# A change to a kernel

A Trainium2 kernel in raw Bass. Each change is traced through the code before it is run; then its result is given, and at the end why.

## The inputs

From the reference program:

~~~python
D_MODEL = 1024
BATCH = 1
SEQ = 1024
DEPTH = 1
H_R = 8
N_R = 64
C_R = H_R * N_R
DECAY_LORA = 64
AAA_LORA = 64
GATE_LORA = 128
RW_SIZES = (C_R, C_R, C_R, DECAY_LORA, AAA_LORA, GATE_LORA)
RW_COLS = sum(RW_SIZES)
LNX_EPS = 64e-5
H_M = 4
DK_M = 64
DV_M = 128
C_MQK = H_M * DK_M
C_MV = H_M * DV_M
ML_SIZES = (C_MQK, C_MQK, C_MV, C_MV, H_M, H_M)
ML_COLS = sum(ML_SIZES)
QK_CONV = 4
CHUNK = 64
GATE_CAP = 15.0
N_IN = RW_COLS + ML_COLS
D_MIX = C_R + C_MV
D_FF = 2816
FFN_CONV = 3
NORM_EPS = 1e-6
_first_inputs = first_inputs
_narrow_inputs = first_inputs
D_RNN = 1024
RNN_BLOCKS = 8
RNN_BLOCK_W = D_RNN // RNN_BLOCKS
CONV_W = 4
LRU_C = 8.0
N_HEADS = 8
QK_NOPE = 128
QK_ROPE = 64
QK_DIM = QK_NOPE + QK_ROPE
V_DIM = 128
Q_LORA = 256
KV_LORA = 256
ROPE_THETA = 10000.0
Q_BLOCK = 128
N_GROUPS = 8
EXPERTS_PER_GROUP = 8
N_EXPERTS = N_GROUPS * EXPERTS_PER_GROUP
TOP_K = 2
D_EXPERT = 256
MOE_BLOCK = 128
EPS = 1e-6
_drawn_inputs = setup_inputs
def setup_inputs(seed=0):
    out = dict(first_inputs(seed))
    for name, value in second_inputs(seed + 1).items():
        if name != "x":
            out[name + "_2"] = value
    return out
def setup_inputs(seed=0):
    import zlib
    import numpy as np
    out = dict(_drawn_inputs(seed))
    spreads = {}
    factors = {'conv_b_2': 7.234,
     'lru_ba_2': 64.0,
     'lru_bx_2': 64.0,
     'q_norm_g_2': 8.0,
     'kv_norm_g_2': 8.0,
     'qk_norm_q_g_2': 8.0,
     'qk_norm_k_g_2': 8.0,
     'router_bg_2': 64.0,
     'router_be_2': 64.0,
     'lru_wa_2': 4.461,
     'norm2_g_2': 4.715}
    for name, (base, spread) in spreads.items():
        noise = np.random.default_rng([zlib.crc32(name.encode()), seed]).standard_normal(out[name].shape)
        drawn = base * np.exp(spread * noise) if base else spread * noise
        out[name] = __import__('jax').numpy.asarray(drawn.astype(out[name].dtype))
    for name, factor in factors.items():
        out[name] = (out[name] * factor).astype(out[name].dtype)
    return out
~~~

## The kernel

This version passes the check below. Parts that the changes do not touch are left out, as marked.

~~~python
import math
from contextlib import ExitStack
import numpy as np
import concourse.bass as bass
from concourse import mybir
F32 = mybir.dt.float32
F32R = mybir.dt.float32r
I32 = mybir.dt.int32
U32 = mybir.dt.uint32
ALU = mybir.AluOpType
ACT = mybir.ActivationFunctionType
AX = mybir.AxisListType
P = 128
SEQ = 1024
HALF = 512
DM = 1024
DT = DM // P
# ... lines 18 to 23 left out
    def sem(name):
        held.append(nc.alloc_semaphore(f"{prefix}_{name}"))
        return held[-1]
# ... lines 27 to 34 left out
def split_matmuls(pe, out, w_hi, w_lo, x_hi, x_lo, first, last):
    pe.matmul(out, w_hi, x_hi, start=first, stop=False)
    pe.matmul(out, w_hi, x_lo, start=False, stop=False)
    return pe.matmul(out, w_lo, x_hi, start=False, stop=last)
# ... lines 39 to 47 left out
    at, table = 0, {}
# ... lines 49 to 58 left out
    at, table = 0, {}
# ... lines 60 to 65 left out
CONST, NCONST = _const_table()
# ... lines 67 to 126 left out
    kpe = w2[:, 2560:2624]
# ... lines 128 to 151 left out
        self.eng, self.sem, self.n = eng, sem, 0
# ... lines 153 to 156 left out
    def settle(self):
        self.eng.wait_ge(self.sem, self.n)
    def link(self, ins):
        self(ins)
        self.settle()
def mlstm_stage(nc, proj, rows_src, dec_src, y_out, V, C):
    NH, DK, NC, LC, W = 4, 64, 4, 256, P + 1
# ... lines 164 to 168 left out
    with ExitStack() as ctx:
        sb = lambda n, s, d=F32: ctx.enter_context(nc.sbuf_tensor(f"ml_{n}", s, d))
        sem = stage_semaphores(nc, ctx, "ml")
        qk, vT, o_sig = sb("qk", [P, 4, SEQ]), sb("vT", [P, 4, SEQ]), sb("o_sig", [P, NH, SEQ])
        neg_m, e1 = sb("neg_m", [P, NH, SEQ]), sb("e1", [P, 2, SEQ])
        rows, cols = sb("rows", [3 * NH, SEQ]), sb("cols", [P, DT, 3, NH])
        dec = sb("dec", [P, 2, NC])
        qs = sb("qs", [P, 2, SEQ])
# ... lines 177 to 185 left out
        score = ctx.enter_context(nc.psum_tensor("ml_score", [P, 2, 512], F32))
        num = ctx.enter_context(nc.psum_tensor("ml_num", [P, 2, 512], F32))
        tr = ctx.enter_context(nc.psum_tensor("ml_tr", [P, 2, 512], F32))
# ... lines 189 to 194 left out
        gc_ready, cols_ready, ones_set, arg_ready, exp_done, score_ready, prod_done = (
            sem(n) for n in ("gc_ready", "cols_ready", "ones_set", "arg_ready", "exp_done", "score_ready", "prod_done"))
# ... lines 197 to 200 left out
        stored = [sem(f"stored{i}") for i in range(2)]
# ... lines 202 to 481 left out
        sb = lambda n, s, d=F32: ctx.enter_context(nc.sbuf_tensor(f"rs_{n}", s, d))
        sem = stage_semaphores(nc, ctx, "rs")
# ... lines 484 to 495 left out
        S, S_new = sb("S", [P, 4, CH]), sb("S_new", [P, 4, CH])
# ... lines 497 to 508 left out
        stored = [sem("stored")]
# ... lines 510 to 521 left out
        rows = (slice(0, 64), slice(64, 128))
# ... lines 523 to 544 left out
            def store(b):
                sp.wait_ge(yo_ready, b + 1)
                sp.dma_start(cols(cat[0:4], 2 * CH, b), yo[:, :, :, :].rearrange("p m c t -> p m (c t)")).then_inc(stored[0], 16)
# ... lines 548 to 904 left out
def norm_dense_stage(nc, name, src, w, order, gain, eps_col, V, C, out, make_side, inner=None):
    KT, NH = DT, 2
    NT = len(order)
    ones, ident = C[:, CONST["ones"]:CONST["ones"] + P], C[:, CONST["ident"]:CONST["ident"] + P]
    with ExitStack() as ctx:
        sb = lambda n, s, d=F32: ctx.enter_context(nc.sbuf_tensor(f"{name}_{n}", s, d))
        sem = stage_semaphores(nc, ctx, name)
        READY = 0 if inner is None else 2
        if inner is None:
            x_hi, x_lo = sb("x_hi", [P, KT, SEQ], F32R), sb("x_lo", [P, KT, SEQ], F32R)
            x_part = lambda t, k, h: t[:, k, h * HALF:(h + 1) * HALF]
            w_raw = sb("w_raw", [P, 2, KT * P])
            w_hi, w_lo = sb("w_hi", [P, 3, KT * P], F32R), sb("w_lo", [P, 3, KT * P], F32R)
        else:
            inner_rows, have = inner
            late_hi, late_lo = (have["early"][:, i, :, :].rearrange("p k (a c) -> p (k a) c", a=2) for i in range(2))
            x_hi, x_lo = (have["x_hi"], late_hi), (have["x_lo"], late_lo)
            x_part = lambda t, k, h: t[h][:, k, :]
            w_raw, w_hi, w_lo = have["w_raw"], have["w_hi"], have["w_lo"]
# ... lines 924 to 931 left out
        w_loaded = [sem(f"w_loaded{i}") for i in range(2)]
        stored = [sem(f"stored{i}") for i in range(2)]
        x_split, x_hi_done, w_hi_done, w_lo_done, acc_ready, acc_free, sq_ready, sum_ready, ss_ready, rms_ready, inv_ready, diag_ready = (
# ... lines 935 to 1007 left out
        def _(pe):
            def products(j, h, k):
                ks = slice(k * P, (k + 1) * P)
# ... lines 1011 to 1142 left out
def feed_stage(nc, cat, xT, w_out, w_up, w_down, x1, x2, next_w, early, kept, V, C):
# ... lines 1144 to 1155 left out
    with ExitStack() as ctx:
        sb = lambda n, s, d=F32: ctx.enter_context(nc.sbuf_tensor(f"ff_{n}", s, d))
        sem = stage_semaphores(nc, ctx, "ff")
        x_hi, x_lo, w_raw, w_hi, w_lo, sums, gains_2, gain_sq = (
# ... lines 1160 to 1179 left out
        w_loaded, aux_loaded, x_loaded, stored, x1_stored = (
            [sem(f"{n}{i}") for i in range(2)] for n in ("w_loaded", "aux_loaded", "x_loaded", "stored", "x1_stored"))
        c_hi_done, c_split, w_hi_done, w_lo_done, acc_ready, acc_free, part_done = (
# ... lines 1183 to 1190 left out
        ones, ident = C[:, CONST["ones"]:CONST["ones"] + P], C[:, CONST["ident"]:CONST["ident"] + P]
# ... lines 1192 to 1303 left out
        def _(pe):
            def out_products(n, h, k):
                ks, hs = slice(k * P, (k + 1) * P), slice(h * HALF, (h + 1) * HALF)
                return split_matmuls(pe, acc[:, (2 * n + h) % 4, :], w_hi[:, n % 3, ks], w_lo[:, n % 3, ks], c_hi(k)[:, hs], c_lo(k)[:, hs],
                                     k == K_ORDER[0], k == K_ORDER[-1])
            def up_products(f, t, k):
                j, q, ks = first_unit["up", f] + t, first_job["up", f] + t, slice(k * P, (k + 1) * P)
# ... lines 1311 to 1326 left out
            for f in range(2):
# ... lines 1328 to 1351 left out
                for n in range(DT):
                    q = first_job["down", f] + n
                    pe.wait_ge(acc_free, q - 3)
                    for k in range(KF):
# ... lines 1356 to 1361 left out
                        ks = slice(kc * P, (kc + 1) * P)
# ... lines 1363 to 1527 left out
class RwkvSide(Side):
# ... lines 1529 to 1559 left out
    CONV, GATE_AT, CAP, NH, LC = range(22, 26), 5, 15.0, 4, 256
# ... lines 1561 to 1571 left out
        return None if self.mix_of(i) is None and i not in self.CONV else self.pre[:, 3:]
# ... lines 1573 to 1576 left out
        self.o_buf, self.kept, self.stored = o_buf, kept, stored
# ... lines 1578 to 1600 left out
    def tensor(self, pe, i):
        nc, aux = self.nc, self.aux
        ones = self.C[:, CONST["head_ones"]:CONST["head_ones"] + P]
# ... lines 1604 to 1713 left out
        ts = nc.vector.tensor_scalar
        self.st = st = Steps(dve, self.steps)
# ... lines 1716 to 1730 left out
        nc, st, pre, (cv0, cv1) = self.nc, self.st, self.pre, self.conv
# ... lines 1732 to 1745 left out
        nc, st = self.nc, self.st
        tt, ts, stt, scan = nc.vector.tensor_tensor, nc.vector.tensor_scalar, nc.vector.scalar_tensor_tensor, nc.vector.tensor_tensor_scan
# ... lines 1748 to 1767 left out
        nc, st, V, aux, acc_free = self.nc, self.st, self.V, self.aux, self.acc_free
# ... lines 1769 to 1771 left out
        tt, ts, stt = nc.vector.tensor_tensor, nc.vector.tensor_scalar, nc.vector.scalar_tensor_tensor
# ... lines 1773 to 1841 left out
        tt = nc.gpsimd.tensor_tensor
# ... lines 1843 to 1874 left out
class LruSide(Side):
# ... lines 1876 to 1883 left out
        self.sp_, self.m8, self.m16, self.p8 = sb("sp", [P, 4, DT]), sb("m8", [P, DT]), sb("m16", [P, DT]), sb("p8", [P, DT])
# ... lines 1885 to 1888 left out
        self.pos, self.ang, self.kpe, self.kps = sb("pos", [P, SEQ], I32), sb("ang", [P, SEQ]), sb("kpe", [P, SEQ]), sb("kps", [P, SEQ])
# ... lines 1890 to 1893 left out
        n, at = divmod(i - step, 4)
# ... lines 1895 to 1905 left out
        self.kept, self.stored = kept, stored
    def sync_last(self, sp):
        n = self.kept.index(self.kpe_at)
        sp.wait_ge(self.stored[n % 2], 16 * (n // 2 + 1))
        rows = self.proj[20]
# ... lines 1911 to 1963 left out
        self.st = st = Steps(dve, self.steps)
        tt, ts, stt = nc.vector.tensor_tensor, nc.vector.tensor_scalar, nc.vector.scalar_tensor_tensor
# ... lines 1966 to 1969 left out
        nc, sp_, st = self.nc, self.sp_, self.st
        tt, ts, stt = nc.vector.tensor_tensor, nc.vector.tensor_scalar, nc.vector.scalar_tensor_tensor
# ... lines 1972 to 1983 left out
        st.link(stt(out=sp_[:, 1, :], in0=sp_[:, 3, :], scalar=2.0, in1=sp_[:, 0, :], op0=ALU.mult, op1=ALU.add))
# ... lines 1985 to 1994 left out
        nc, st, pre, cv = self.nc, self.st, self.pre, self.cv
        col = lambda name, j=0: self.V[:, VEC[name] + j:VEC[name] + j + 1]
        tt, ts, stt = nc.vector.tensor_tensor, nc.vector.tensor_scalar, nc.vector.scalar_tensor_tensor
# ... lines 1998 to 2040 left out
        nc, st, ang, t1, t2 = self.nc, self.st, self.ang[:, :], self.cv[:, 0, :], self.cv[:, 1, :]
        ts = nc.vector.tensor_scalar
# ... lines 2043 to 2050 left out
        nc, st, ang, t1, t2 = self.nc, self.st, self.ang[:, :], self.cv[:, 0, :], self.cv[:, 1, :]
        ts, stt = nc.vector.tensor_scalar, nc.vector.scalar_tensor_tensor
# ... lines 2053 to 2055 left out
        st.link(stt(out=t1, in0=ang, scalar=-1.0, in1=ang, op0=ALU.mult, op1=ALU.max))
        ts(t2, t1, -1.0, self.TWO_PI / 4, ALU.mult, ALU.add).then_inc(self.ang_ready, 1)
    def rotations(self, dve):
        nc, st, V, t1, t2 = self.nc, self.st, self.V, self.cv[:, 0, :], self.cv[:, 1, :]
        col = lambda name: V[:, VEC[name]:VEC[name] + 1]
        sin, cos = self.xc[:, :], self.pre[:, 0:SEQ]
        tt, ts, stt = nc.vector.tensor_tensor, nc.vector.tensor_scalar, nc.vector.scalar_tensor_tensor
# ... lines 2063 to 2066 left out
        tt(self.ig[:, :], sin, col("qg_s").to_broadcast([P, SEQ]), ALU.mult).then_inc(self.trig_done, 1)
        dve.wait_ge(self.kpe_loaded, 80)
        st(stt(out=t1, in0=self.kpe[:, :], scalar=col("kg_r"), in1=cos, op0=ALU.mult, op1=ALU.mult))
        st(stt(out=t2, in0=self.kps[:, :], scalar=col("kg_s"), in1=sin, op0=ALU.mult, op1=ALU.mult))
        st.settle()
# ... lines 2072 to 2087 left out
def next_place(nc):
    return -(-nc.sbuf_base // 32) * 32
def latent_attention_stage(nc, proj, latents, w_q, w_kv, trig, out, first_w, hg, ahead, places, V, C):
    H, QD, KT, NQ, LAT = 8, 192, 2, SEQ // P, 256
    WT = KT * P
    col = lambda name, j=0: V[:, VEC[name] + j:VEC[name] + j + 1]
    ones = C[:, CONST["ones"]:CONST["ones"] + P]
# ... lines 2095 to 2097 left out
    with ExitStack() as ctx:
        sb = lambda n, s, d=F32: ctx.enter_context(nc.sbuf_tensor(f"at_{n}", s, d))
        over = lambda n, place, s, d=F32: nc.alloc_sbuf_tensor_at(f"at_{n}", s, d, offset=place)
        sem = stage_semaphores(nc, ctx, "at")
# ... lines 2102 to 2121 stand in the diff
        score = ctx.enter_context(nc.psum_tensor("at_score", [P, 2, 1024], F32))
        tr = ctx.enter_context(nc.psum_tensor("at_tr", [P, 2, 512], F32))
        ob = ctx.enter_context(nc.psum_tensor("at_ob", [P, 512], F32))
        pb = ctx.enter_context(nc.psum_tensor("at_pb", [P, 512], F32))
        x_loaded, w_loaded, wv_loaded = ([sem(f"{n}{i}") for i in range(k)] for n, k in (("x_loaded", 4), ("w_loaded", 2), ("wv_loaded", 2)))
        kpe_loaded, krot_loaded, trig_loaded, swapped = (sem(n) for n in ("kpe_loaded", "krot_loaded", "trig_loaded", "swapped"))
        x_hi_done, x_split, x_squared, w_hi_done, w_lo_done, wv_hi_done, wv_lo_done, kpe_squared = (
            sem(n) for n in ("x_hi_done", "x_split", "x_squared", "w_hi_done", "w_lo_done", "wv_hi_done", "wv_lo_done", "kpe_squared"))
        q_made, k_made, r_made, v_made, s_made = (sem(n) for n in ("q_made", "k_made", "r_made", "v_made", "s_made"))
        q_evicted, k_evicted, r_evicted, q_squared, k_squared, r_squared, s_read, v_copied = (
            sem(n) for n in ("q_evicted", "k_evicted", "r_evicted", "q_squared", "k_squared", "r_squared", "s_read", "v_copied"))
        q_lat_ready, kv_lat_ready, kv_sum_ready, kpe_sum_ready, kv_rms_ready, kv_inv_ready, kv_root_ready, q_eps_ready, key_mean_ready = (
            sem(n) for n in ("q_lat_ready", "kv_lat_ready", "kv_sum_ready", "kpe_sum_ready", "kv_rms_ready", "kv_inv_ready", "kv_root_ready",
                             "q_eps_ready", "key_mean_ready"))
        sq_added, sums_ready, mean_ready, roots_ready, rotated, k_ready, scales_ready, logs_ready, steps = (
# ... lines 2137 to 2142 stand in the diff
            for b in range(NQ):
                trs.append(trs[-1] + b // 4 + 1)
# ... lines 2145 to 2148 left out
        fs = lambda f: slice(f * HALF, (f + 1) * HALF)
        tiles_of = lambda g: 3 if g % 2 == 0 else 2
        q_bank = lambda g, f: score[:, 0, fs(f)] if g == 0 else pb[:, :]
        r_bank = lambda p, f: score[:, 1, fs(f)] if p == 0 else pb[:, :]
        k_bank = lambda g, f: tr[:, f, :] if g == 0 else pb[:, :]
        sum_bank = lambda g: ob[:, 0:NQ] if g == 0 else pb[:, 0:NQ]
        v_bank = lambda j: score[:, 1, 0:HALF] if j < NQ and j % 2 else pb[:, :]
        every = [(h, b) for h in range(H) for b in range(NQ)]
        late_v, j = {}, NQ
        for h in range(H // 2 - 1):
            for at in (((0, 0), (0, 1)) if h % 2 == 0 else ()) + ((3, 1), (4, 0)):
                if j < 2 * NQ:
                    late_v[h, at[0], at[1]] = j
                    j += 1
        @block.sync
        def _(sp):
# ... lines 2165 to 2184 stand in the diff
            sp.dma_start(wv_raw[:, 0, :, :], w_kv[H:H + 4].rearrange("t p c -> p t c")).then_inc(wv_loaded[0], 16)
            sp.dma_start(kpe[:, :], proj[20]).then_inc(kpe_loaded, 16)
            sp.dma_start(krot[:, :], trig[2]).then_inc(krot_loaded, 16)
            sp.dma_start(cos_q[:, :], trig[0]).then_inc(trig_loaded, 16)
# ... lines 2189 to 2191 left out
            sp.dma_start(wv_raw[:, 1, :, :], w_kv[H + 4:2 * H].rearrange("t p c -> p t c")).then_inc(wv_loaded[1], 16)
            for h in range(H):
                if h + 2 < H:
                    head_weights(h + 2)
# ... lines 2196 to 2221 stand in the diff
            def low_latent(k):
                dve.wait_ge(x_hi_done, k + 1)
                stt(out=x_lo[:, k, :], in0=x_raw[:, k, :], scalar=V[:, gains[k]:gains[k] + 1], in1=x_hi[:, k, :], op0=ALU.mult,
                    op1=ALU.subtract).then_inc(x_split, 1)
            def add_rotary(g):
                rows = slice(64 * (g % 2), 64 * (g % 2) + 64)
                dve.wait_ge(q_squared, 2 * g + 2)
                dve.wait_ge(r_squared, 2 * (g // 2) + 2)
                tt(q_sq[rows, :], q_sq[rows, :], qr_sq[rows, :], ALU.add).then_inc(sq_added, 1)
            def key_sums(g, f):
                dve.wait_ge(s_made, 2 * g + f + 1)
                stt(out=k_sq[:, fs(f)], in0=k_bank(g, f), scalar=1.0 / QD, in1=key_mean[:, fs(f)], op0=ALU.mult, op1=ALU.add).then_inc(s_read, 1)
            def query_mean(g):
                dve.wait_ge(sums_ready, g + 1)
                stt(out=q_mean[:, :], in0=sum_bank(g), scalar=1.0 / QD, in1=q_eps[:, :], op0=ALU.mult, op1=ALU.add).then_inc(mean_ready, 1)
            def rotate_cos(p):
# ... lines 2238 to 2259 stand in the diff
                if g >= 2:
                    dve.wait_ge(prob_ready, NQ * (g - 1))
                st(ts(neg_scale[:, u, :], q_inv[:, :], -(QD ** -0.5), None, ALU.mult))
                st(ts(q_scale[:, u, :], q_inv[:, :], QD ** -0.5, None, ALU.mult))
                st.settle()
                dve.sem_inc(scales_ready, 1)
            def maximum(h, b):
                n = NQ * h + b
                u, w = n % 2, (b + 1) * P
                dve.wait_ge(score_ready, n + 1)
# ... lines 2270 to 2273 left out
            def normalise(h, b):
                n = NQ * h + b
                u, w = n % 2, (b + 1) * P
                dve.wait_ge(prob_ready, n + 1)
                st.link(nc.vector.reciprocal(rinv[:, n:n + 1], total[:, n:n + 1]))
                ts(pr[:, u, 0:w], pr[:, u, 0:w], rinv[:, n:n + 1], None, ALU.mult).then_inc(norm_ready, 1)
# ... lines 2280 to 2289 stand in the diff
            low_values(0)
            dve.wait_ge(q_lat_ready, 1)
            st.link(ts(q_eps[:, :], pb[:, 0:NQ], 1.0 / LAT, 1e-6, ALU.mult, ALU.add))
# ... lines 2293 to 2298 left out
            dve.wait_ge(kpe_sum_ready, 1)
            st(ts(kpe_mean, score[:, 1, :], 1.0 / QD, 1e-6, ALU.mult, ALU.add))
# ... lines 2301 to 2319 stand in the diff
                g = h + 1
                if n >= 3:
# ... lines 2322 to 2325 left out
                if g == H:
# ... lines 2327 to 2330 left out
                if b == 3:
                    key_sums(g, 1)
                    query_mean(g)
                    if g % 2 == 0:
# ... lines 2335 to 2350 stand in the diff
        @block.scalar
# ... lines 2352 to 2359 stand in the diff
            def high_latent(k):
                act.wait_ge(x_loaded[k], 16)
                nc.scalar.activation(x_hi[:, k, :], x_raw[:, k, :], ACT.Copy, scale=V[:, gains[k]:gains[k] + 1]).then_inc(x_hi_done, 1)
            def square_latent(k):
                nc.scalar.activation(x_sq[:, k, :], x_raw[:, k, :], ACT.Square).then_inc(x_squared, 1)
            def take_query(g, f):
# ... lines 2366 to 2368 left out
                if g >= 2:
                    act.wait_ge(score_ready, NQ * (g - 1))
                nc.scalar.activation(q_sq[:, fs(f)], q_bank(g, f), ACT.Square).then_inc(q_squared, 1)
                nc.scalar.activation(q_g[:, g % 2, fs(f)], q_bank(g, f), ACT.Copy, scale=col("qg_n")).then_inc(q_evicted, 1)
            def take_key(g, f):
                act.wait_ge(k_made, 2 * g + f + 1)
                if g:
                    act.wait_ge(k_ready, 2 * g - 1 + f)
                if g >= 2:
                    act.wait_ge(score_ready, NQ * (g - 1))
                nc.scalar.activation(k_sq[:, fs(f)], k_bank(g, f), ACT.Square).then_inc(k_squared, 1)
                nc.scalar.activation(k_g[:, g % 2, fs(f)], k_bank(g, f), ACT.Copy, scale=col("kg_n")).then_inc(k_evicted, 1)
            def take_rotary(p, f):
# ... lines 2382 to 2391 stand in the diff
                nc.scalar.activation(v_tok[:, 4 * i:4 * i + 4, t * P:(t + 1) * P], v_bank(j).rearrange("p (h d) -> p h d", h=4), ACT.Copy,
                                     scale=kv_inv[:, t:t + 1]).then_inc(v_copied, 1)
            def logarithms(g):
                act.wait_ge(s_read, 2 * g + 2)
                nc.scalar.activation(k_sq[:, :], k_sq[:, :], ACT.Ln).then_inc(logs_ready, 1)
                act.wait_ge(mean_ready, g + 1)
                nc.scalar.activation(q_root[:, :], q_mean[:, :], ACT.Ln).then_inc(logs_ready, 1)
            def rates(g):
                act.wait_ge(logs_ready, 2 * g + 2)
                nc.scalar.activation(k_sq[:, :], k_sq[:, :], ACT.Exp, scale=-0.5).then_inc(roots_ready, 1)
# ... lines 2402 to 2404 left out
            def probs(h, b):
                n = NQ * h + b
# ... lines 2407 to 2412 left out
            def copies(h, b):
                n = NQ * h + b
                for k in range(b // 4 + 1):
# ... lines 2416 to 2419 left out
                    nc.scalar.copy(prT[:, n % 2, k * 512:k * 512 + w], tr[:, (trs[n] + k) % 2, 0:w]).then_inc(tr_copied, 1)
            high_weights(0)
# ... lines 2422 to 2430 left out
            nc.scalar.activation(kpe_sq[:, :], kpe[:, :], ACT.Square).then_inc(kpe_squared, 1)
# ... lines 2432 to 2439 left out
            nc.scalar.activation(kv_rms[:, :], ob[:, 0:NQ], ACT.Sqrt, bias=eps, scale=1.0 / LAT).then_inc(kv_rms_ready, 1)
            act.wait_ge(kv_inv_ready, 1)
            for j in range(NQ // 2):
# ... lines 2443 to 2452 stand in the diff
            for n, (h, b) in enumerate(every):
                g = h + 1
                if b == 7 and g + 1 < H:
                    take_key(g + 1, 0)
                probs(h, b)
                if b == 0 and g < H:
                    take_key(g, 1)
                if b == 1 and g < H and g % 2 == 0:
                    take_rotary(g // 2, 1)
                if b == 2 and g < H:
# ... lines 2463 to 2465 left out
                if b == 5 and g < H:
                    rates(g)
                if b == 0 and g < H and g % 2 == 0:
                    take_rotary(g // 2, 0)
                if b == 1 and g < H:
                    take_query(g, 0)
                if (h, b, 0) in late_v:
# ... lines 2473 to 2482 stand in the diff
                    nc.scalar.copy(to_split[m][2], to_split[m][1]).then_inc(ahead_hi, 1)
            copies(*every[-1])
        @block.tensor
        def _(pe):
# ... lines 2487 to 2490 left out
            def query(g, f):
                if g:
                    take_bank(lambda: pe.wait_ge(q_evicted, 2 * g + f + 1))
# ... lines 2494 to 2500 stand in the diff
                if p:
                    take_bank(lambda: pe.wait_ge(r_evicted, 2 * p + f + 1))
# ... lines 2503 to 2509 stand in the diff
                if g:
                    take_bank(lambda: pe.wait_ge(k_evicted, 2 * g + f + 1))
# ... lines 2512 to 2518 stand in the diff
                i, t = divmod(j, NQ)
                if i == 0:
                    if j >= 2:
                        pe.wait_ge(v_copied, j - 1)
                    if j == NQ - 1:
                        last[0] = lambda: pe.wait_ge(v_copied, NQ)
                else:
                    take_bank(lambda: pe.wait_ge(v_copied, j + 1))
                pe.wait_ge(wv_lo_done, i + 1)
                for k in range(KT):
                    at, ks = slice(t * P, (t + 1) * P), slice(k * P, (k + 1) * P)
                    mm = split_matmuls(pe, v_bank(j), x_hi[:, KT + k, at], x_lo[:, KT + k, at], wv_hi[:, i, :, ks], wv_lo[:, i, :, ks],
                                       k == 0, k == KT - 1)
                mm.then_inc(v_made, 1)
            def key_sums(g, f):
# ... lines 2534 to 2536 left out
                pe.matmul(k_bank(g, f), ones, k_sq[:, fs(f)], start=True, stop=True).then_inc(s_made, 1)
            def query_sums(g):
# ... lines 2539 to 2543 left out
                for t in range(NQ):
                    mm = pe.matmul(sum_bank(g)[:, t:t + 1], q_sq[:, t * P:(t + 1) * P], ones[:, 0:1], start=True, stop=True, skip_group_check=True)
                mm.then_inc(sums_ready, 1)
            def latent_columns(s, bank):
                for t in range(NQ):
                    for k in range(KT):
                        mm = pe.matmul(bank[:, t:t + 1], x_sq[:, KT * s + k, t * P:(t + 1) * P], ones[:, 0:1], start=k == 0, stop=k == KT - 1,
                                       skip_group_check=True)
                return mm
            def scores(h, b):
                n = NQ * h + b
                u, hu = n % 2, h % 2
                if b % 4 == 0:
# ... lines 2557 to 2570 stand in the diff
                pe.wait_ge(norm_ready, n + 1)
                for k in range(b // 4 + 1):
# ... lines 2573 to 2578 left out
            def values(h, b):
                n = NQ * h + b
                pe.wait_ge(tr_copied, trs[n + 1])
                if b == 0:
                    pe.wait_ge(v_copied, NQ * (h // 4 + 1))
                if n >= 1:
                    pe.wait_ge(ob_copied, n)
                else:
                    pe.wait_ge(mean_ready, 1)
                o = ob[:, 0:P]
# ... lines 2589 to 2593 left out
            pe.wait_ge(w_lo_done, 1)
            for k in range(KT):
                pe.wait_ge(x_split, k + 1)
# ... lines 2597 to 2603 stand in the diff
            latent_columns(0, pb).then_inc(q_lat_ready, 1)
            pe.wait_ge(x_split, 2 * KT)
# ... lines 2606 to 2608 left out
            latent_columns(1, ob).then_inc(kv_lat_ready, 1)
            pe.wait_ge(q_evicted, 2)
            pe.wait_ge(q_squared, 2)
            for f in range(2):
                for k in range(KT):
                    mm = pe.matmul(score[:, 0, fs(f)], ones, x_sq[:, KT + k, fs(f)], start=k == 0, stop=k == KT - 1)
            mm.then_inc(kv_sum_ready, 1)
            pe.wait_ge(r_evicted, 2)
            pe.wait_ge(r_squared, 2)
            pe.wait_ge(kpe_squared, 1)
            for f in range(2):
                mm = pe.matmul(score[:, 1, fs(f)], ones[0:64, :], kpe_sq[0:64, fs(f)], start=True, stop=True)
# ... lines 2621 to 2624 left out
            for j in range(1, NQ // 2):
# ... lines 2626 to 2629 left out
            for j in range(NQ // 2, NQ):
# ... lines 2631 to 2634 left out
            for n, (h, b) in enumerate(every):
                g = h + 1
                if n == 0:
                    pe.wait_ge(v_copied, NQ)
# ... lines 2639 to 2669 left out
def merge_stage(nc, hg, att, x2, f_rows, proj, w, br_a, h1, router, router_b, w13, ew2, ahead, wide, at, wa, wb, wa_loaded, wb_loaded, xb, gathered, u_tok, table,
                tok_id, y_id, gates, blk_expert, V, C):
    NT, KT, READY = 3 * DT, DT, 2
    with ExitStack() as ctx:
        sb = lambda n, s, d=F32: ctx.enter_context(nc.sbuf_tensor(f"mr_{n}", s, d))
        sem = stage_semaphores(nc, ctx, "mr")
        tiles = lambda t: t[:, :].rearrange("p (k c) -> p k c", c=SEQ)
        w_raw, w_front, _, a_hi = ahead
# ... lines 2678 to 2682 left out
        w_hi = [w_front[:, 0, :], w_front[:, 1, :], w_back[:, 0, :]]
        w_lo = [w_back[:, 1 + s, :] for s in range(3)]
# ... lines 2685 to 2721 left out
        w_loaded = [sem(f"w_loaded{i}") for i in range(2)]
        aux_loaded = [sem(f"aux_loaded{i}") for i in range(2)]
        br_loaded = [sem(f"br_loaded{i}") for i in range(2)]
        stored = [sem(f"stored{i}") for i in range(2)]
        ut_stored = [sem(f"ut_stored{i}") for i in range(2)]
        x_hi_done, x_split, b_hi_done, b_split, m_ready, m_hi_done, m_split, w_hi_done, w_lo_done, acc_ready, acc_free, sig_ready, h1_stored = (
# ... lines 2728 to 2738 left out
        ones = C[:, CONST["ones"]:CONST["ones"] + P]
# ... lines 2740 to 2836 left out
        def _(pe):
            def products(i, h, k):
                hi, lo = (b_hi, b_lo) if i // DT == 1 else (a_hi, a_lo)
                ks, hs = slice(k * P, (k + 1) * P), slice(h * HALF, (h + 1) * HALF)
# ... lines 2841 to 2906 left out
        def _(dve):
# ... lines 2908 to 3017 left out
            over = lambda a: a.unsqueeze(1).to_broadcast([P, DT, 64])
# ... lines 3019 to 3100 left out
        sb = lambda n, s, d=F32: ctx.enter_context(nc.sbuf_tensor(f"ex_{n}", s, d))
        sem = stage_semaphores(nc, ctx, "ex")
# ... lines 3103 to 3110 left out
        stored = [sem(f"stored{i}") for i in range(2)]
# ... lines 3112 to 3301 left out
def program(nc, a, out):
# ... lines 3303 to 3315 left out
    with ExitStack() as ctx:
        V = ctx.enter_context(nc.sbuf_tensor("vecs_sb", [P, NVEC], F32))
        C = ctx.enter_context(nc.sbuf_tensor("consts_sb", [P, NCONST], F32))
# ... lines 3319 to 3343 left out
        wide, at = {}, {}
# ... lines 3345 to 3350 left out
        xb = ctx.enter_context(nc.sbuf_tensor("ex_xb", [P, 2, DM], F32))
# ... lines 3352 to 3379 left out
~~~

## The check

Each version is built for the chip and then run in the instruction-level simulator with its race detector on. The run must end, and the outputs must be finite and agree with the reference within bounds. A version can fail by a data race, a semaphore race, a deadlock, NaN or inf, wrong values, a read of memory that it has not written, or a refusal by the build. The simulator fills memory that was never written with NaN and refuses most reads of bytes that still belong to an earlier tile.

## Change 1, to the kernel above

~~~diff
--- before.py
+++ after.py
@@ -2102,20 +2102,27 @@
         x_hi, x_lo = (over(n, places["a_hi"] + 4 * i * 4 * SEQ, [P, 4, SEQ], F32R) for i, n in enumerate(("x_hi", "x_lo")))
         wv_hi, wv_lo = (over(n, places["w"] + i * 8 * SEQ, [P, 2, 4, WT], F32R) for i, n in enumerate(("wv_hi", "wv_lo")))
         wv_raw = over("wv_raw", places["xb"], [P, 2, 4, WT])
-        w_raw, w_hi, w_lo = sb("w_raw", [P, 2, 3, WT]), sb("w_hi", [P, 2, 3, WT], F32R), sb("w_lo", [P, 2, 3, WT], F32R)
+        w_raw, w_hi, w_lo = sb("w_raw", [P, 5, WT]), sb("w_hi", [P, 5, WT], F32R), sb("w_lo", [P, 5, WT], F32R)
+        w_at = lambda g: slice(0, 3) if g % 2 == 0 else slice(3, 5)
         v_place = next_place(nc)
         v_tok = sb("v_tok", [P, H, SEQ])
         x_sq = over("x_sq", v_place + 4 * 4 * SEQ, [P, 4, SEQ])
-        q_g, k_g, k_r, qrot = (sb(n, [P, 2, SEQ]) for n in ("q_g", "k_g", "k_r", "qrot"))
-        q_sq, k_sq, qr_sq, qs = (sb(n, [P, SEQ]) for n in ("q_sq", "k_sq", "qr_sq", "qs"))
+        q_g, k_g = (sb(n, [P, 2, SEQ]) for n in ("q_g", "k_g"))
+        rot_w = sb("rot_w", [P, 2, SEQ], F32R)
+        kr_hi = [over("kr_hi0", places["xb"], [P, SEQ], F32R), sb("kr_hi1", [P, SEQ], F32R)]
+        kr_lo = [sb(f"kr_lo{u}", [P, SEQ], F32R) for u in range(2)]
+        q_sq, k_sq, qr_sq, qrot = (sb(n, [P, SEQ]) for n in ("q_sq", "k_sq", "qr_sq", "qrot"))
+        qs_place = next_place(nc)
+        qs = sb("qs", [P, SEQ])
+        rot_lo = over("rot_lo", qs_place, [P, SEQ], F32R)
         cos_q, sin_q, krot, key_mean = (sb(n, [P, SEQ]) for n in ("cos_q", "sin_q", "krot", "key_mean"))
         pr_place = next_place(nc)
         pr, prT = sb("pr", [P, 2, SEQ]), sb("prT", [P, 2, SEQ])
         x_raw = over("x_raw", pr_place, [P, 4, SEQ])
         kpe_mean, kv_mean, kv_root = pr[:, 0, :], pr[:, 1, :], prT[:, 0, :]
         o_place = next_place(nc)
-        o_sb = sb("o_sb", [P, 2, SEQ])
-        kpe, kpe_sq = (over(n, o_place + 4 * i * SEQ, [P, SEQ]) for i, n in enumerate(("kpe", "kpe_sq")))
+        o_sb = sb("o_sb", [P, 2, HALF])
+        kpe, kpe_sq = over("kpe", o_place, [P, SEQ]), k_sq
         q_eps, kv_rms, kv_inv, q_mean, q_root, q_inv = (sb(n, [P, NQ]) for n in ("q_eps", "kv_rms", "kv_inv", "q_mean", "q_root", "q_inv"))
         q_scale, neg_scale = sb("q_scale", [P, 2, NQ]), sb("neg_scale", [P, 2, NQ])
         mx, bias, total, rinv = (sb(n, [P, 64]) for n in ("mx", "bias", "total", "rinv"))
@@ -2137,6 +2144,8 @@
             sem(n) for n in ("sq_added", "sums_ready", "mean_ready", "roots_ready", "rotated", "k_ready", "scales_ready", "logs_ready", "steps"))
         score_ready, bias_ready, prob_ready, norm_ready, tr_ready, tr_copied, ob_ready, ob_copied = (
             sem(n) for n in ("score_ready", "bias_ready", "prob_ready", "norm_ready", "tr_ready", "tr_copied", "ob_ready", "ob_copied"))
+        rot_hi_done, rot_lo_done, rot_loaded, shared_ready, kr_hi_done = (
+            sem(n) for n in ("rot_hi_done", "rot_lo_done", "rot_loaded", "shared_ready", "kr_hi_done"))
         stored = [sem(f"stored{i}") for i in range(2)]
         trs = [0]
         for h in range(H):
@@ -2165,20 +2174,21 @@
             def head_weights(g):
                 if g >= 2:
                     sp.wait_ge(w_lo_done, g - 1)
-                sp.dma_start(w_raw[:, g % 2, 0, :], w_q[g]).then_inc(w_loaded[g % 2], 16)
+                i = 3 * (g % 2)
+                sp.dma_start(w_raw[:, i, :], w_q[g]).then_inc(w_loaded[g % 2], 16)
                 if g % 2 == 0:
-                    sp.dma_start(w_raw[:, 0, 2, :], w_q[H + g // 2]).then_inc(w_loaded[0], 16)
-                sp.dma_start(w_raw[:, g % 2, 1, :], w_kv[g]).then_inc(w_loaded[g % 2], 16)
-            def store(h):
-                sp.wait_ge(ob_copied, NQ * (h + 1))
-                sp.dma_start(out[h], o_sb[:, h % 2, :]).then_inc(stored[h % 2], 16)
+                    sp.dma_start(w_raw[:, 2, :], w_q[H + g // 2]).then_inc(w_loaded[0], 16)
+                sp.dma_start(w_raw[:, i + 1, :], w_kv[g]).then_inc(w_loaded[g % 2], 16)
+            def store(h, f):
+                sp.wait_ge(ob_copied, NQ * h + NQ // 2 * (f + 1))
+                sp.dma_start(out[h][:, fs(f)], o_sb[:, f, :]).then_inc(stored[f], 16)
             def swap(p):
                 sp.wait_ge(r_evicted, 2 * p + 2)
                 if p:
-                    sp.wait_ge(rotated, p)
+                    sp.wait_ge(rot_loaded, 32 * p)
                 for r in range(0, P, 64):
-                    sp.dma_start(qs[r:r + 32, :], qrot[r + 32:r + 64, p % 2, :]).then_inc(swapped, 16)
-                    sp.dma_start(qs[r + 32:r + 64, :], qrot[r:r + 32, p % 2, :]).then_inc(swapped, 16)
+                    sp.dma_start(qs[r:r + 32, :], qrot[r + 32:r + 64, :]).then_inc(swapped, 16)
+                    sp.dma_start(qs[r + 32:r + 64, :], qrot[r:r + 32, :]).then_inc(swapped, 16)
             head_weights(0)
             for k in range(KT, 2 * KT):
                 sp.dma_start(x_raw[:, k, :], latents[k]).then_inc(x_loaded[k], 16)
@@ -2196,26 +2206,34 @@
                 if h % 2 and h + 1 < H:
                     swap((h + 1) // 2)
                 if h:
-                    store(h - 1)
+                    store(h - 1, 1)
+                if h + 1 < H:
+                    store(h, 0)
                 if h == H - 1:
                     sp.wait_ge(v_copied, 2 * NQ)
                     for n, (at, raw_at, _) in enumerate(to_split):
                         sp.dma_start(raw_at, at).then_inc(ahead_loaded[n], 16)
-            store(H - 1)
-            for u in range(2):
-                sp.wait_ge(stored[u], 16 * H // 2)
+            for f in range(2):
+                store(H - 1, f)
+            for f in range(2):
+                sp.wait_ge(stored[f], 16 * H)
         @block.gpsimd
         def _(pool):
             for k in range(KT):
                 pool.dma_start(x_raw[:, k, :], latents[k]).then_inc(x_loaded[k], 16)
+            for g in range(H):
+                rows, at = slice(64 * (g % 2), 64 * (g % 2) + 64), slice(64 - 64 * (g % 2), 128 - 64 * (g % 2))
+                pool.wait_ge(rot_lo_done, g + 1)
+                if g >= 2:
+                    pool.wait_ge(score_ready, NQ * (g - 1))
+                pool.dma_start(rot_w[at, g % 2, :], rot_lo[rows, :]).then_inc(rot_loaded, 16)
         @block.vector
         def _(dve):
             st = Steps(dve, steps)
             tt, ts, stt = nc.vector.tensor_tensor, nc.vector.tensor_scalar, nc.vector.scalar_tensor_tensor
             def low_weights(g):
                 dve.wait_ge(w_hi_done, g + 1)
-                n = tiles_of(g)
-                tt(w_lo[:, g % 2, 0:n, :], w_raw[:, g % 2, 0:n, :], w_hi[:, g % 2, 0:n, :], ALU.subtract).then_inc(w_lo_done, 1)
+                tt(w_lo[:, w_at(g), :], w_raw[:, w_at(g), :], w_hi[:, w_at(g), :], ALU.subtract).then_inc(w_lo_done, 1)
             def low_values(i):
                 dve.wait_ge(wv_hi_done, i + 1)
                 tt(wv_lo[:, i, :, :], wv_raw[:, i, :, :], wv_hi[:, i, :, :], ALU.subtract).then_inc(wv_lo_done, 1)
@@ -2238,22 +2256,26 @@
                 dve.wait_ge(swapped, 64 * (p + 1))
                 if p == 0:
                     dve.wait_ge(trig_loaded, 32)
-                st(tt(qrot[:, p % 2, :], qrot[:, p % 2, :], cos_q[:, :], ALU.mult))
+                st(tt(qrot[:, :], qrot[:, :], cos_q[:, :], ALU.mult))
             def rotate_sin(p):
                 st(tt(qs[:, :], qs[:, :], sin_q[:, :], ALU.mult))
             def rotate_sum(p):
                 st.settle()
-                tt(qrot[:, p % 2, :], qrot[:, p % 2, :], qs[:, :], ALU.add).then_inc(rotated, 1)
+                tt(qrot[:, :], qrot[:, :], qs[:, :], ALU.add).then_inc(rotated, 1)
+            def split_rotary(g):
+                rows = slice(64 * (g % 2), 64 * (g % 2) + 64)
+                dve.wait_ge(rot_hi_done, g + 1)
+                tt(rot_lo[rows, :], qrot[rows, :], rot_w[rows, g % 2, :], ALU.subtract).then_inc(rot_lo_done, 1)
             def scale_keys(g, f):
-                u, rows = g % 2, slice(64 * (g % 2), 64 * (g % 2) + 64)
+                u = g % 2
                 dve.wait_ge(roots_ready, 2 * g + 1)
                 dve.wait_ge(k_evicted, 2 * g + 2)
-                st(tt(k_g[:, u, fs(f)], k_g[:, u, fs(f)], k_sq[:, fs(f)], ALU.mult))
-                if g >= 2:
-                    dve.wait_ge(score_ready, NQ * (g - 1))
-                st(tt(k_r[rows, u, fs(f)], krot[rows, fs(f)], k_sq[rows, fs(f)], ALU.mult))
-                st.settle()
-                dve.sem_inc(k_ready, 1)
+                st.link(tt(k_g[:, u, fs(f)], k_g[:, u, fs(f)], k_sq[:, fs(f)], ALU.mult))
+                tt(k_sq[:, fs(f)], krot[:, fs(f)], k_sq[:, fs(f)], ALU.mult).then_inc(shared_ready, 1)
+            def split_shared(g, f):
+                u, rows = g % 2, slice(64 * (g % 2), 64 * (g % 2) + 64)
+                dve.wait_ge(kr_hi_done, 2 * g + f + 1)
+                tt(kr_lo[u][rows, fs(f)], k_sq[rows, fs(f)], kr_hi[u][rows, fs(f)], ALU.subtract).then_inc(k_ready, 1)
             def query_scales(g):
                 u = g % 2
                 dve.wait_ge(roots_ready, 2 * g + 2)
@@ -2280,10 +2302,12 @@
             def outputs(h, b):
                 n = NQ * h + b
                 dve.wait_ge(ob_ready, n + 1)
-                if b == 0 and h >= 2:
-                    dve.wait_ge(stored[h % 2], 16 * (h // 2))
-                nc.vector.tensor_copy(o_sb[:, h % 2, b * P:(b + 1) * P], ob[:, 0:P]).then_inc(ob_copied, 1)
-            st(nc.vector.memset(k_r[:, :, :], 0.0))
+                if b % 4 == 0 and h:
+                    dve.wait_ge(stored[b // 4], 16 * h)
+                nc.vector.tensor_copy(o_sb[:, b // 4, (b % 4) * P:(b % 4 + 1) * P], ob[:, 0:P]).then_inc(ob_copied, 1)
+            for u in range(2):
+                rows = slice(64 - 64 * u, 128 - 64 * u)
+                st(ts(kr_lo[u][rows, :].rearrange("p (a c) -> p a c", a=DT), ones[rows, :].unsqueeze(1).to_broadcast([64, DT, P]), 0.0, None, ALU.mult))
             low_weights(0)
             for k in range(2 * KT):
                 low_latent(k)
@@ -2301,19 +2325,22 @@
             st.settle()
             tt(key_mean[:, :], kv_mean, kpe_mean, ALU.mult).then_inc(key_mean_ready, 1)
             dve.wait_ge(key_mean_ready, 1)
+            rotate_cos(0)
+            rotate_sin(0)
+            rotate_sum(0)
             for f in range(2):
                 key_sums(0, f)
             dve.wait_ge(q_eps_ready, 1)
             query_mean(0)
-            rotate_cos(0)
-            rotate_sin(0)
-            rotate_sum(0)
+            split_rotary(0)
             dve.wait_ge(kv_root_ready, 1)
             dve.wait_ge(krot_loaded, 16)
             st.link(tt(krot[:, :], krot[:, :], kv_root, ALU.mult))
+            scale_keys(0, 0)
             query_scales(0)
+            scale_keys(0, 1)
             for f in range(2):
-                scale_keys(0, f)
+                split_shared(0, f)
             low_weights(1)
             low_values(1)
             for n, (h, b) in enumerate(every):
@@ -2335,16 +2362,17 @@
                         rotate_cos(g // 2)
                 if b == 4 and g % 2 == 0:
                     rotate_sin(g // 2)
-                if b == 5:
-                    if g % 2 == 0:
-                        rotate_sum(g // 2)
+                    rotate_sum(g // 2)
+                if b == 5 and g + 1 < H:
+                    low_weights(g + 1)
                 if b == 6:
+                    split_rotary(g)
                     scale_keys(g, 0)
                     query_scales(g)
-                    if g + 1 < H:
-                        low_weights(g + 1)
+                    split_shared(g, 0)
                 if b == 7:
                     scale_keys(g, 1)
+                    split_shared(g, 1)
             normalise(*every[-1])
             for last in every[-3:]:
                 outputs(*last)
@@ -2352,8 +2380,7 @@
         def _(act):
             def high_weights(g):
                 act.wait_ge(w_loaded[g % 2], 16 * (g // 2 + 1) * tiles_of(g))
-                n = tiles_of(g)
-                nc.scalar.copy(w_hi[:, g % 2, 0:n, :], w_raw[:, g % 2, 0:n, :]).then_inc(w_hi_done, 1)
+                nc.scalar.copy(w_hi[:, w_at(g), :], w_raw[:, w_at(g), :]).then_inc(w_hi_done, 1)
             def high_values(i):
                 act.wait_ge(wv_loaded[i], 16)
                 nc.scalar.copy(wv_hi[:, i, :, :], wv_raw[:, i, :, :]).then_inc(wv_hi_done, 1)
@@ -2382,10 +2409,22 @@
                 act.wait_ge(r_made, 2 * p + f + 1)
                 if p:
                     act.wait_ge(sq_added, 2 * p)
-                if p >= 2:
-                    act.wait_ge(score_ready, 2 * NQ * (p - 1))
+                    act.wait_ge(rot_lo_done, 2 * p)
                 nc.scalar.activation(qr_sq[:, fs(f)], r_bank(p, f), ACT.Square).then_inc(r_squared, 1)
-                nc.scalar.copy(qrot[:, p % 2, fs(f)], r_bank(p, f)).then_inc(r_evicted, 1)
+                nc.scalar.copy(qrot[:, fs(f)], r_bank(p, f)).then_inc(r_evicted, 1)
+            def high_rotary(g):
+                rows = slice(64 * (g % 2), 64 * (g % 2) + 64)
+                act.wait_ge(rotated, g // 2 + 1)
+                if g >= 2:
+                    act.wait_ge(score_ready, NQ * (g - 1))
+                nc.scalar.copy(rot_w[rows, g % 2, :], qrot[rows, :]).then_inc(rot_hi_done, 1)
+            def high_shared(g, f):
+                act.wait_ge(shared_ready, 2 * g + f + 1)
+                if g >= 2:
+                    act.wait_ge(score_ready, NQ * (g - 1))
+                if g == 0:
+                    act.wait_ge(wv_lo_done, 1)
+                nc.scalar.copy(kr_hi[g % 2][:, fs(f)], k_sq[:, fs(f)]).then_inc(kr_hi_done, 1)
             def evict_values(j):
                 i, t = divmod(j, NQ)
                 act.wait_ge(v_made, j + 1)
@@ -2443,10 +2482,13 @@
                 evict_values(j)
             act.wait_ge(key_mean_ready, 1)
             nc.scalar.activation(kv_root, kv_mean, ACT.Sqrt).then_inc(kv_root_ready, 1)
+            high_rotary(0)
             logarithms(0)
             rates(0)
             for j in range(NQ // 2, NQ):
                 evict_values(j)
+            for f in range(2):
+                high_shared(0, f)
             high_weights(1)
             high_values(1)
             take_key(1, 0)
@@ -2473,10 +2515,14 @@
                     evict_values(late_v[h, b, 0])
                 if n >= 1:
                     copies(*every[n - 1])
+                if b == 4 and g + 1 < H:
+                    high_weights(g + 1)
                 if b == 4 and g < H:
                     logarithms(g)
-                if b == 5 and g + 1 < H:
-                    high_weights(g + 1)
+                if b == 5 and g < H:
+                    high_rotary(g)
+                if b >= 6 and g < H:
+                    high_shared(g, b - 6)
                 if g == H and 2 <= b < 6:
                     m = b - 2
                     act.wait_ge(ahead_loaded[m], 16)
@@ -2494,7 +2540,7 @@
                     pe.wait_ge(w_lo_done, g + 1)
                 for k in range(KT):
                     ks = slice(k * P, (k + 1) * P)
-                    mm = split_matmuls(pe, q_bank(g, f), w_hi[:, g % 2, 0, ks], w_lo[:, g % 2, 0, ks], x_hi[:, k, fs(f)], x_lo[:, k, fs(f)],
+                    mm = split_matmuls(pe, q_bank(g, f), w_hi[:, 3 * (g % 2), ks], w_lo[:, 3 * (g % 2), ks], x_hi[:, k, fs(f)], x_lo[:, k, fs(f)],
                                        k == 0, k == KT - 1)
                 mm.then_inc(q_made, 1)
             def rotary(p, f):
@@ -2503,7 +2549,7 @@
                     pe.wait_ge(w_lo_done, 2 * p + 1)
                 for k in range(KT):
                     ks = slice(k * P, (k + 1) * P)
-                    mm = split_matmuls(pe, r_bank(p, f), w_hi[:, 0, 2, ks], w_lo[:, 0, 2, ks], x_hi[:, k, fs(f)], x_lo[:, k, fs(f)],
+                    mm = split_matmuls(pe, r_bank(p, f), w_hi[:, 2, ks], w_lo[:, 2, ks], x_hi[:, k, fs(f)], x_lo[:, k, fs(f)],
                                        k == 0, k == KT - 1)
                 mm.then_inc(r_made, 1)
             def key(g, f):
@@ -2512,7 +2558,7 @@
                     pe.wait_ge(w_lo_done, g + 1)
                 for k in range(KT):
                     ks = slice(k * P, (k + 1) * P)
-                    mm = split_matmuls(pe, k_bank(g, f), w_hi[:, g % 2, 1, ks], w_lo[:, g % 2, 1, ks], x_hi[:, KT + k, fs(f)], x_lo[:, KT + k, fs(f)],
+                    mm = split_matmuls(pe, k_bank(g, f), w_hi[:, 3 * (g % 2) + 1, ks], w_lo[:, 3 * (g % 2) + 1, ks], x_hi[:, KT + k, fs(f)], x_lo[:, KT + k, fs(f)],
                                        k == 0, k == KT - 1)
                 mm.then_inc(k_made, 1)
             def value(j):
@@ -2557,14 +2603,15 @@
                     pe.wait_ge(k_ready, 2 * h + 1 + b // 4)
                 if b == 0:
                     pe.wait_ge(q_evicted, 2 * h + 2)
-                    pe.wait_ge(rotated, h // 2 + 1)
+                    pe.wait_ge(rot_loaded, 16 * (h + 1))
                 if n >= 2:
                     pe.wait_ge(prob_ready, n - 1)
                 for f in range(b // 4 + 1):
                     w = min(512, (b + 1) * P - f * 512)
                     o = score[:, u, f * 512:f * 512 + w]
                     pe.matmul(o, q_g[:, hu, b * P:(b + 1) * P], k_g[:, hu, f * 512:f * 512 + w], start=True, stop=False)
-                    mm = pe.matmul(o, qrot[:, (h // 2) % 2, b * P:(b + 1) * P], k_r[:, hu, f * 512:f * 512 + w], start=False, stop=True)
+                    pe.matmul(o, rot_w[:, hu, b * P:(b + 1) * P], kr_hi[hu][:, f * 512:f * 512 + w], start=False, stop=False)
+                    mm = pe.matmul(o, rot_w[:, hu, b * P:(b + 1) * P], kr_lo[hu][:, f * 512:f * 512 + w], start=False, stop=True)
                 mm.then_inc(score_ready, 1)
             def transposes(h, b):
                 n = NQ * h + b
@@ -2597,7 +2644,7 @@
                 ks = slice(k * P, (k + 1) * P)
                 for f in range(2):
                     for bank, i, made in ((q_bank(0, f), 0, q_made), (r_bank(0, f), 2, r_made)):
-                        mm = split_matmuls(pe, bank, w_hi[:, 0, i, ks], w_lo[:, 0, i, ks], x_hi[:, k, fs(f)], x_lo[:, k, fs(f)], k == 0, k == KT - 1)
+                        mm = split_matmuls(pe, bank, w_hi[:, i, ks], w_lo[:, i, ks], x_hi[:, k, fs(f)], x_lo[:, k, fs(f)], k == 0, k == KT - 1)
                         if k == KT - 1:
                             mm.then_inc(made, 1)
             pe.wait_ge(x_squared, KT)
~~~

### Trace

1. Hunks in order.
- Buffers: `w_raw/w_hi/w_lo` become five slots with `w_at`. `k_r` is replaced by `kr_hi[2]` and `kr_lo[2]`. `qrot` becomes single, and `rot_w` [P,2,SEQ] F32R is new. `rot_lo` lies over `qs`, and `kr_hi[0]` over `places["xb"]`. `o_sb` is halved, and `kpe_sq` becomes `k_sq`.
- Semaphores: `rot_hi_done, rot_lo_done, rot_loaded, shared_ready, kr_hi_done`.
- Sync: slot indices, half-head stores, and `swap` waits on `rot_loaded`.
- Pool: eight moves `rot_lo` → `rot_w`.
- Vector: `split_rotary`, `split_shared`, changed `scale_keys`, `outputs` and zero fill, a reordered prologue, and loop work at b=4..7.
- Scalar: `high_rotary`, `high_shared`, a changed `take_rotary`, and `high_weights` at b=4.
- Tensor: slot indices, the `rot_loaded` wait, and three matmuls per score piece.

2. Space. Weights fall by 3 KiB. `q_g,k_g,k_r,qrot` took 32 KiB; their successors take 16+8+4+8+4 = 40 KiB. `o_sb` falls by 4 KiB. The net growth is 1 KiB, and the stage total cannot be formed from the printed lines.

3. Weight slots. Even g uses 0,1,2 and odd g uses 3,4. `i = 3 * (g % 2)` gives q at 0 or 3, kv at 1 or 4, rotary at 2. The w_loaded targets stay 48·(g//2+1) and 32·(g//2+1). `high_weights(g+1)` at b=4 overwrites the slot of g-1, whose readers precede `key(g,1)` on the tensor queue. `take_key(g,1)` at b=0 already waited for that. The raw slots close with `sp.wait_ge(w_lo_done, g - 1)`.

4. Score algebra. `rot_w[:, u]` holds high parts in the head's 64 rows and low parts in the other 64. `kr_hi` holds the high key in all rows. `kr_lo` holds the low key in the head's rows and zero elsewhere. The sum is hi·hi + lo·hi + hi·lo. The zero fill covers rows 64:128 for u=0 and 0:64 for u=1, and 8×128 = 1024 columns match. `k_sq` comes from a ones matmul, so every row carries the same sum. The old slices took `krot` in either half of the rows, as the new full-row product does.

5. Is the Pool move legal? A float32r destination counts as a cast, and the Trainium skill's DMA page ties casting to GpSimd issue. The move is on `pool`. The partition shift of 64 is by slices on dim 0.

6. `rot_lo` over `qs`. `split_rotary(0)` runs after `rotated` and `rot_hi_done`, hence after `rotate_sum(0)` read `qs`. Head 1 writes rows 64:128 while move 0 reads 0:64. `swap(1)` waits `rot_loaded` 32, both moves complete. `swap(3)` waits 96, six moves. The counter cannot be filled by a later move: `split_rotary(1)` at (0,6) follows scores(0,0), which waited for 16.

7. Single `qrot`. `take_rotary(1)` at (1,0) waits `rot_lo_done` 2; both splits have read by then, and each followed its high copy. The swap reads finished before `rotate_cos`, through `swapped`.

8. Reuse of `rot_w`, `kr_hi`, `kr_lo` for g=2. The high copies and the Pool wait `score_ready` 8, all of head 0. `kr_lo` follows `kr_hi_done`, which carries the same wait. For g=7 the target is 48, heads 0..5, and head 5 was the last user of slot 1.

9. `kr_hi[0]` covers 4 KiB of `xb`, exactly `wv_raw[:, 0]`. Its reader `low_values(0)` is closed by `act.wait_ge(wv_lo_done, 1)`. The loads ahead at h=7 follow `store(6, 1)`, hence every head-6 score.

10. Stores. `outputs(h,0)` waits `stored[0]` 16h and `outputs(h,4)` waits `stored[1]` 16h. For h=1, `store(0,0)` is issued at sync trip 0 and `store(0,1)` at trip 1 after `swap(1)`, whose `r_evicted` 4 comes at (1,1). `outputs(1,4)` is issued about three trips after its block. The last targets are 128 and each half gets eight stores.

11. Could Vector and Scalar deadlock at b=6? `split_shared(g,0)` waits `kr_hi_done` 2g+1, from Scalar's b=6 after `copies(h,5)`. That needs the transposes of (h,5), hence `normalise(h,5)`, whose place in the loop is left out. The two score buffers and the wait `prob_ready, n - 1` suggest at most one block ahead, so scores(h+1,0), which needs `k_ready` 2g+1, would come at b=7. At b=7 `take_key(g+1,0)` waits 2g+1, produced at b=6. No cycle appears in printed lines.

12. `k_sq` inside the loop. The in-place product follows `st.link`. `take_key(g+1,f)` waits `k_ready` 2g+1+f, raised after both the high copy and the subtraction have read that half.

13. `kpe_sq` is now `k_sq`. Scalar writes `activation(kpe_sq[:, :], kpe[:, :], ACT.Square)`. Tensor reads it in `pe.matmul(score[:, 1, fs(f)], ones[0:64, :], kpe_sq[0:64, fs(f)]...)`, after `r_evicted` 2, `r_squared` 2 and `kpe_squared` 1. Who orders the next write? `take_key(0,f)` also writes `k_sq` by Square. Its waits are only `k_made` f+1, because `if g:` skips the `k_ready` wait and `g >= 2` skips the other. Before the change the two buffers were separate, so no wait was needed.

14. Where is `take_key(0,f)` called? From `kv_rms` to the loop Scalar's printed lines hold no such call, yet `logarithms(0)` needs the sums. So it stands before `kv_rms`, in left-out lines. If it precedes the kpe square, that square would overwrite the key squares instead. If it follows, safety needs `k_made` to come after the kpe matmuls, or an unseen wait on `kpe_sum_ready`.

15. Where is `key(0,f)` on Tensor? `pe.wait_ge(x_split, 2 * KT)` stands before three left-out lines and `latent_columns(1, ob)`. Nothing printed between that wait and the kpe matmuls reads the key half of `x_lo`; only `key` (or `value`) does. That points to `key(0,f)` there, ahead of the kpe matmuls. `k_made` would then be 2 while Tensor still has the latent columns, four `kv_sum` matmuls and the kpe matmuls to do. Scalar may write `k_sq` meanwhile. The exact call lines are left out, so this is strong but not certain.

16. Ranking. The slots, moves, stores and high/low splits close. The open access is the prologue write of `k_sq` by `take_key(0,f)` against Tensor's read through `kpe_sq`; no printed wait covers it, and the printed `x_split` wait suggests the unsafe order. The forecast is a data race on `k_sq`. A pass would need `key(0,f)` after the kpe sum, or a hidden wait.

Verdict before the run: it fails with a data race (chance of passing: 37 in 100).

### Result

The version failed with a data race.

~~~text
RaceCondition: Single-core race (core 0)
WRITE(at_k_sq) without proper synchronization with prior op WRITE(at_k_sq) which is Activation instruction #796, but this WRITE is only synchronized with Activation instructions through #793.
Prior Instruction I-19284 : ACT Activation wait:S[at_kpe_loaded]>=16 out=[dt.float32@at_k_sq_set:[[1024, 128], [1, 1024]]] in=[dt.float32@at_kpe_18042_set:[[1024, 128], [1, 1024]], 0, 1, 0] func=ActivationFunctionType.Square  update:S[at_kpe_squared]++1
Current Instruction I-19300 : ACT Activation wait:S[at_k_made]>=1 out=[dt.float32@at_k_sq_set:[[1024, 128], [1, 512]]] in=[dt.float32@at_tr_set:[[1024, 128], [1, 512]], 0, 1, 0] func=ActivationFunctionType.Square  update:S[at_k_squared]++1
~~~

## Trying a fix

Step 13 found it: the current write I-19300, `take_key(0,0)` waiting `at_k_made` 1, is ordered only after Activation #793, while I-19284, #796, wrote `kpe_sq` into the same `at_k_sq`. The square needs a buffer idle until `key_mean_ready`; `q_g` slot 1 is one.

~~~diff
--- before.py
+++ after.py
@@ -2123,5 +2123,5 @@
         o_place = next_place(nc)
         o_sb = sb("o_sb", [P, 2, HALF])
-        kpe, kpe_sq = over("kpe", o_place, [P, SEQ]), k_sq
+        kpe, kpe_sq = over("kpe", o_place, [P, SEQ]), q_g[:, 1, :]
         q_eps, kv_rms, kv_inv, q_mean, q_root, q_inv = (sb(n, [P, NQ]) for n in ("q_eps", "kv_rms", "kv_inv", "q_mean", "q_root", "q_inv"))
         q_scale, neg_scale = sb("q_scale", [P, 2, NQ]), sb("neg_scale", [P, 2, NQ])
~~~

`q_g` slot 1 is first written by `take_query(1, 0)` at block 1, after Scalar waited `key_mean_ready`; that signal follows the kpe square, its matmuls and `kpe_sum_ready`. Slot 0 is disjoint and no space is added. The shape stays [P, SEQ], and slices of slices already occur. The remaining risk is a second fault in the new rotary or shared-key ordering behind left-out lines, or values beyond the bounds. Chance of passing: 83 in 100.

The patched version passed the check.

The run confirms that moving `kpe_sq` to `q_g[:, 1, :]` cures the fault for the check and that the check meets no second fault behind it; the patched version was not run on a chip. The patch adds no wait and no space and gives up no part of the change. The prologue's left-out calls stay unseen, and no run tested the change's other hunks alone.

## Why change 1 failed

The deciding rule is the check's, as the message shows it: issue order on Scalar's queue does not by itself count as synchronization of two overlapping SBUF writes. A wait must carry the first write's completion, or an explicit drain must stand between them. Had `key(0, 0)` followed Tensor's `pe.wait_ge(kpe_squared, 1)`, `k_made` would have carried it.

Before the change `kpe_sq` had its own 4 KiB beside `kpe` at `o_place`, so the two writes shared no bytes.

On a chip. This kernel was not run on a chip.

The trace in hindsight. The trace reached the right alias and the right second writer, but ranked a different pair. Step 16 set `take_key(0,f)` against Tensor's read through `kpe_sq`; the message names Scalar's own earlier write of the same bytes, which step 13 quotes without testing as a write pair.

Step 13 decided the forecast, and its reading of the waits holds.

Steps 14 and 15 rested on left-out lines. The result settles that the kpe square was issued before `take_key(0, 0)`, and that `k_made` 1 does not carry `kpe_squared`, as step 15 inferred. Tensor's kpe matmuls stand after its wait on `kpe_squared`, so they were not ordered before `take_key(0, 0)` either: the pair that step 16 ranked was open too, though the message names the other one. Step 11 left the place of `normalise` open; the patched version's pass shows that no deadlock follows from it. The patched version has neither the Scalar pair nor the Tensor pair.

To carry over, for the check. When a scratch buffer is renamed onto one that another helper writes, list every write and read of both names in the prologue, including two writes on the same engine. For the first trip, count only the waits that `if g:` guards leave in force.
